# A change to a kernel

A Trainium2 kernel in raw Bass. Each change is traced through the code before it is run; then its result is given, and at the end why.

## The inputs

From the reference program:

~~~python
D_MODEL = 1024
BATCH = 1
SEQ = 512
DEPTH = 1
MIX_WIDTH = D_MODEL
CONV_WIDTH = MIX_WIDTH // 2
CONV_GROUPS = 8
CONV_K = 3
HGRN_WIDTH = MIX_WIDTH - CONV_WIDTH
HGRN_HEAD_DIM = 128
HGRN_HEADS = HGRN_WIDTH // HGRN_HEAD_DIM
CHUNK = 64
IN_COLS = 3 * CONV_WIDTH + 4 * HGRN_WIDTH
N_MEM = 256
MEM_HEADS = 4
MEM_HEAD_DIM = D_MODEL // MEM_HEADS
PEER_HEADS = 8
PEER_N_KEYS = 128
PEER_N_EXPERTS = PEER_N_KEYS * PEER_N_KEYS
PEER_DK = 128
PEER_TOPK = 16
PEER_BLOCK = 128
EPS = 1e-6
kernel_name = "hymba_conv_hgrn2_memxattn_peer"
_drawn_inputs = setup_inputs
def setup_inputs(seed: int = 0) -> dict:
    key = jax.random.key(seed)
    ks = jax.random.split(key, 24)
    f32 = jnp.float32
    L, D = DEPTH, D_MODEL
    def nrm(k, shape, scale):
        return jax.random.normal(k, shape, f32) * scale
    def gain(k, shape):
        return 1.0 + 0.02 * jax.random.normal(k, shape, f32)
    return {
        "x": jax.random.normal(ks[0], (BATCH, SEQ, D), f32),
        "mem": jax.random.normal(ks[1], (BATCH, N_MEM, D), f32),
        "mix_norm_w": gain(ks[2], (L, D)),
        "w_in": nrm(ks[3], (L, D, IN_COLS), D ** -0.5),
        "conv_w": nrm(ks[4], (L, CONV_K, CONV_WIDTH), CONV_K ** -0.5),
        "conv_norm_w": gain(ks[5], (L, CONV_WIDTH)),
        "hgrn_lb_logits": 0.1 * jax.random.normal(ks[6], (L + 1, HGRN_WIDTH), f32),
        "hgrn_norm_w": gain(ks[7], (L, HGRN_WIDTH)),
        "w_out": nrm(ks[8], (L, MIX_WIDTH, D), MIX_WIDTH ** -0.5),
        "xattn_norm_w": gain(ks[9], (L, D)),
        "mem_norm_w": gain(ks[10], (L, D)),
        "wq_mem": nrm(ks[11], (L, D, D), D ** -0.5),
        "wkv_mem": nrm(ks[12], (L, D, 2 * D), D ** -0.5),
        "wo_mem": nrm(ks[13], (L, D, D), D ** -0.5),
        "ffn_norm_w": gain(ks[14], (L, D)),
        "peer_w_query": nrm(ks[15], (L, D, PEER_HEADS * 2 * PEER_DK), D ** -0.5),
        "peer_sub_keys": nrm(ks[16], (L, PEER_HEADS, 2, PEER_N_KEYS, PEER_DK), PEER_DK ** -0.5),
        "peer_down": nrm(ks[17], (L, PEER_N_EXPERTS, D), D ** -0.5),
        "peer_up": nrm(ks[18], (L, PEER_N_EXPERTS, D), 0.5),
        "final_norm_w": gain(ks[19], (D,)),
    }
def setup_inputs(seed=0):
    import zlib
    import numpy as np
    out = dict(_drawn_inputs(seed))
    spreads = {}
    factors = {'hgrn_lb_logits': 4.178,
     'hgrn_norm_w': 3.102,
     'xattn_norm_w': 6.272,
     'mem_norm_w': 5.1,
     'final_norm_w': 8.062,
     'ffn_norm_w': 7.712}
    for name, (base, spread) in spreads.items():
        noise = np.random.default_rng([zlib.crc32(name.encode()), seed]).standard_normal(out[name].shape)
        drawn = base * np.exp(spread * noise) if base else spread * noise
        out[name] = __import__('jax').numpy.asarray(drawn.astype(out[name].dtype))
    for name, factor in factors.items():
        out[name] = (out[name] * factor).astype(out[name].dtype)
    return out
~~~

## The kernel

This version passes the check below. Parts that the changes do not touch are left out, as marked.

~~~python
from contextlib import ExitStack
import concourse.bass as bass
from concourse import mybir
F32 = mybir.dt.float32
F32R = mybir.dt.float32r
U32 = mybir.dt.uint32
ALU = mybir.AluOpType
ACT = mybir.ActivationFunctionType
AX_X = mybir.AxisListType.X
P = 128
D = 1024
KC = D // P
SEQ = 512
NT = SEQ // P
# ... lines 15 to 19 left out
CH = 64
NCH = SEQ // CH
MH = 4
DH = D // MH
PH = 8
NK = 128
TK = 16
NEG = -3.0e38
EPS = 1e-6
RING = 4
FRONT = 84
RAW0, RAW = 68, 16
USED = FRONT + RAW
ST = NT - 1
# ... lines 34 to 41 stand in the diff
HOTS = 3
PER_GROUP = 6
GROUPS = STEPS // PER_GROUP
DURING = AHEAD + PER_GROUP * GROUPS
DCH = DN // CH
# ... lines 47 to 61 stand in the diff
    ctx = ExitStack()
    with ctx:
        def sem(name):
            return ctx.enter_context(nc.semaphore(name))
        KB = 256
        with ExitStack() as over:
            def aliased(name, kb, shape, now):
                if kb > now:
                    over.enter_context(nc.sbuf_tensor(f"pad{kb}", [P, (kb - now) * KB], F32))
                return over.enter_context(nc.sbuf_tensor(name, [P] + shape, F32R))
            w_low = aliased("w_low", 28, [RING, D], 0)
            w_hi = aliased("w_high", 44, [RING, D], 44)
            hT_half = [aliased("hT_high", 60, [KC, SEQ], 60), aliased("hT_low", 76, [KC, SEQ], 76)]
            up_lo = aliased("up_low", 92, [4, D], 92)
            up_hi = aliased("up_high", 140, [4, D], 108)
            wgt_half = [aliased("wgt_high", 172, [4, DN], 156), aliased("wgt_low", 180, [4, DN], 178)]
            memT_half = [aliased("memT_high", 188, [KC, NM], 186), aliased("memT_low", 196, [KC, NM], 196)]
# ... lines 79 to 85 stand in the diff
            a = where[:, int(kb * KB):int(kb * KB) + n]
            if len(dims) == 2:
                return a.rearrange("p (a b) -> p a b", a=dims[0])
            if len(dims) == 3:
                return a.rearrange("p (a b c) -> p a b c", a=dims[0], b=dims[1])
            return a
        x = at(0, NT * D, NT, D)
        vec = at(16, NV)
        ident = at(16.5, P)
        ones = at(17, P)
        iota = at(17.5, P)
# ... lines 97 to 107 left out
        ring = at(28, RING * D, RING, D)
        hn = at(92, NT * D, NT, D)
# ... lines 110 to 120 left out
        S = at(92, HH * NCH * P, HH, NCH, P)
# ... lines 122 to 129 left out
        score = at(140, NT * 16 * NK, NT, 16 * NK)
        keysT = at(172, 16 * NK, 16, NK)
        class TopK:
            def __init__(self, lists, small):
# ... lines 134 to 140 left out
                self.posf = at(small + 4.5, 2 * PH * TK, 2, PH, TK)
                self.ebest = at(small + 5.5, PH * TK, PH, TK)
                self.hk = at(small + 6, 3 * P, 3, P)
        dense_k, sparse_k = TopK(108, 124), TopK(184, 92)
# ... lines 145 to 151 stand in the diff
        rows_b = [at(116 + 4 * j, D) for j in range(RING_B)]
        rows_c = [at(28 + 4 * j, D) if j < 4 else at(60 + 4 * j, D) for j in range(RING_C)]
        h_row = psum[:, 6:8, :].rearrange("p a b -> p (a b)")
        fin_out = at(60, NT * D, NT, D)
        iota_ps = psum[:, 3, 0:P]
# ... lines 157 to 162 stand in the diff
        gates = [at(116 + 6 * q, DCH * GT * CH, DCH, GT * CH) for q in range(4)]
        hidr = at(196, 4 * DN, 4, DN)
        ld_mem, ld_vec, ld_fin, ld_keys = (sem(n) for n in ("ld_mem", "ld_vec", "ld_fin", "ld_keys"))
        ld_x = [sem(f"ld_x{t}") for t in range(NT)]
        wt = [sem(f"weight_slot{s}") for s in range(RING)]
        block_used = sem("block_used")
        high_ready = sem("high_ready")
        low_ready = sem("low_ready")
        ld_ffn, h_row_ready, idx_ready = sem("ld_ffn"), sem("h_row_ready"), sem("idx_ready")
        ld_a = [sem(f"ld_down_rows_a{j}") for j in range(RING_A)]
        ld_b = [sem(f"ld_down_rows_b{j}") for j in range(RING_B)]
        ld_c = [sem(f"ld_up_rows{j}") for j in range(RING_C)]
        dot_done, gel3_ready, sparse_added = sem("dot_done"), sem("gel3_ready"), sem("sparse_added")
        up_high, up_low = sem("up_high"), sem("up_low")
        consts = sem("consts")
        class Norm:
            def __init__(self, name, src, dst, hT, tiles, gain, col, banks):
                self.src, self.dst, self.hT, self.tiles, self.gain, self.col, self.banks = src, dst, hT, tiles, gain, col, banks
                self.root, self.h, self.tr, self.high, self.ready = (
                    sem(f"{name}_{s}") for s in ("root", "h", "transposed", "high", "ready"))
# ... lines 183 to 185 left out
        ffnn = Norm("ffn", x, hn, hT_half, DT, V_FFN, 12, (4, 5, 6, 7))
# ... lines 187 to 189 left out
        bank_free = sem("bank_free")
        i_out, k_out, v_out = sem("i_out"), sem("k_out"), sem("v_out")
        i_done, v_done = sem("i_done"), sem("v_done")
        lb_diff, lb_exp = sem("lb_diff"), sem("lb_exp")
        fg_ready, logf_ready, G_ready, expG_ready, qk_ready = (
            sem(n) for n in ("fg_ready", "logf_ready", "G_ready", "expG_ready", "qk_ready"))
        conv_y, conv_sq, conv_sum, conv_root = (sem(n) for n in ("conv_y", "conv_sq", "conv_sum", "conv_root"))
        a_zero = sem("a_zero")
        ke_tr, ke_out, a_done, a_ready = (sem(n) for n in ("ke_tr", "ke_out", "a_done", "a_ready"))
        u_done, s_ready, o_done, o_sq, o_sum, o_root = (
            sem(n) for n in ("u_done", "s_ready", "o_done", "o_sq", "o_sum", "o_root"))
        mix_done, x_mixed = sem("mix_done"), sem("x_mixed")
        q_out, sc_done, sc_max, sc_exp, p_ready, p_tr, pT_out, ao_done, ao_out = (
            sem(n) for n in ("q_out", "sc_done", "sc_max", "sc_exp", "p_ready", "p_tr", "pT_out", "ao_done", "ao_out"))
        att_done, x_att = sem("att_done"), sem("x_att")
        qp_out, pk_done, pk_out = sem("qp_out"), sem("pk_done"), sem("pk_out")
        qs_out, ks_done, ks_out = sem("qs_out"), sem("ks_done"), sem("ks_out")
# ... lines 207 to 212 stand in the diff
        ld_hid = [sem(f"ld_hid{s}") for s in range(4)]
        hid_stored = [sem(f"hid_stored{s}") for s in range(2)]
        gelu_out, w_raw, w_high, w_ready, up_done, out_done, x_added = (
            sem(n) for n in ("gelu_out", "w_raw", "w_high", "w_ready", "up_done", "out_done", "x_added"))
        ao_high, y_ready = sem("ao_high"), sem("y_ready")
        fin_root, fin_y, out_stored = (sem(n) for n in ("fin_root", "fin_y", "out_stored"))
        dve_step, act_step, pool_step = sem("dve_step"), sem("act_step"), sem("pool_step")
        class Steps:
            def __init__(self, eng, own):
                self.eng, self.own, self.n = eng, own, 0
            def put(self, ins):
                ins.then_inc(self.own, 1)
                self.n += 1
            def end(self):
                self.eng.wait_ge(self.own, self.n)
# ... lines 228 to 232 left out
        def _(sp):
            def load_block(b, s):
                sp.dma_start(ring[:, s, :], front_w[bass.ds(b, 1)].rearrange("b p n -> (b p) n")).then_inc(wt[s], 16)
            def load_down(i, s):
                sp.dma_start(ring[:, s, :], down_in[bass.ds(i, 1)].rearrange("b p n -> (b p) n")).then_inc(wt[s], 16)
            for s in range(RING):
                sp.wait_ge(ld_x[1 + 2 * (s // 2)], 16)
                load_block(s, s)
            sp.dma_start(mem, mem_in.rearrange("(t p) d -> p t d", p=P)).then_inc(ld_mem, 16)
            sp.dma_start(fin_w, final_in.to_broadcast([P, D])).then_inc(ld_fin, 16)
            with sp.Fori(1, FRONT // RING) as r:
                for s in range(RING):
                    sp.wait_ge(block_used, r * RING + (s + 1 - RING))
                    load_block(r * RING + s, s)
            with sp.Fori(FRONT // RING, USED // RING) as r:
                for s in range(RING):
                    sp.wait_ge(block_used, r * RING + (s + 1 - RING))
                    load_block(r * RING + (s - RAW), s)
            with sp.Fori(0, NK // RING) as r:
                for s in range(RING):
                    sp.wait_ge(block_used, r * RING + (USED + s + 1 - RING))
                    load_down(r * RING + s, s)
            def load_up(i, s):
                sp.dma_start(uraw[:, s, :], up_in[bass.ds(i, 1)].rearrange("b p n -> (b p) n")).then_inc(ld_up[s], 16)
# ... lines 257 to 263 stand in the diff
            for u in range(4):
# ... lines 265 to 271 stand in the diff
                sp.wait_ge(hid_stored[s], 16 * (SPILL // 2))
            for u in range(4, KEEP):
                if u % 4 == 0:
                    if u > 4:
                        sp.wait_ge(w_raw, u - 4)
                    load_gates(block_of(u + 2 * GT), (u // 4 + 2) % 4)
                sp.wait_ge(up_done, u - 3)
                load_up(block_of(u), u % 4)
            def next_block(u, i, s, quad=True):
                if s % 4 == 0 and quad:
                    sp.wait_ge(w_raw, u - 4)
                    load_gates(i + 2 * GT, (s // 4 + 2) % 4)
                sp.wait_ge(w_raw, u - 3)
                load_hid(i, s % 4)
                sp.wait_ge(up_done, u - 3)
# ... lines 287 to 292 left out
            for n, t in enumerate(TILES_LAST):
                sp.wait_ge(fin_y, n + 1)
                sp.dma_start(out[t * P:(t + 1) * P, :], fin_out[:, t, :]).then_inc(out_stored, 16)
            sp.wait_ge(out_stored, 16 * NT)
        @block.gpsimd
        def _(pool):
# ... lines 299 to 321 left out
            def down_row(k):
                if k < DOTS_A:
                    slot, landed, ring, ahead = k % RING_A, ld_a, rows_a, RING_A
                else:
# ... lines 326 to 333 stand in the diff
                low(FRONT + i, i % 4)
                if i == FIRST_GATHER:
                    pool.wait_ge(idx_ready, 1)
                    while k < RING_A:
                        down_row(k)
                        k += 1
# ... lines 340 to 357 stand in the diff
                if k >= RING_C:
                    pool.wait_ge(sparse_added, k - RING_C + 1)
                nc.gpsimd.indirect_dma_start(rows_c[k % RING_C], None, up_rows,
                                             bass.IndirectOffsetOnAxis(idx3[:, k:k + 1].bitcast(U32), 0))\
                    .then_inc(ld_c[k % RING_C], 16)
        @block.scalar
        def _(act):
# ... lines 365 to 367 left out
            act.sem_inc(bank_free, 4)
            act.sem_inc(gelu_out, 2)
            act.sem_inc(gate_out, 3)
# ... lines 371 to 374 left out
            def root(u, t, n):
# ... lines 376 to 378 left out
                nc.scalar.activation(rs[:, cols], ms[:, cols], ACT.Exp, scale=-0.5).then_inc(u.root, 1)
# ... lines 380 to 385 left out
            def norm_high(u, chunks=range(KC)):
                for k in chunks:
                    act.wait_ge(u.tr, k + 1)
                    nc.scalar.activation(u.hT[0][:, k, 0:u.tiles * P], psum[:, u.banks[k % 4], 0:u.tiles * P], ACT.Copy,
                                         scale=vec[:, u.gain + k:u.gain + k + 1]).then_inc(u.high, 1)
            def high(b, s, landed):
                act.wait_ge(wt[s], landed)
                nc.scalar.activation(w_hi[:, s, :], ring[:, s, :], ACT.Copy).then_inc(high_ready, 1)
# ... lines 394 to 505 left out
            def attention_exp(h):
                act.wait_ge(sc_max, h + 1)
                for t in range(NT):
                    bank = 2 * ((h + 1) % 2) + t // 2
                    nc.scalar.activation(prob[:, h % 2, t, :], psum[:, bank, (t % 2) * NM:(t % 2 + 1) * NM], ACT.Exp,
                                         scale=DH ** -0.5, bias=nmx[:, 4 * (h % 2) + t:4 * (h % 2) + t + 1],
                                         accum_out=den[:, 4 * (h % 2) + t:4 * (h % 2) + t + 1]).then_inc(sc_exp, 1)
            attention_exp(0)
            for h in range(MH):
# ... lines 515 to 519 left out
                for c in range(2):
                    act.wait_ge(ao_done, 2 * h + c + 1)
                    nc.scalar.activation(hT_half[0][:, 2 * h + c, :], psum[:, 6 + c, :], ACT.Copy).then_inc(ao_high, 1)
            act.dma_start(keysT, keys_in).then_inc(ld_keys, 16)
            act.dma_start(ffn_row, ffn_in.to_broadcast([P, D])).then_inc(ld_ffn, 16)
# ... lines 525 to 531 left out
            for k in range(KC):
                act.wait_ge(ffns.tr, k // 4 + 1)
                nc.scalar.activation(hT_s[:, k, :], psum[:, k // 4, k % 4 * P:(k % 4 + 1) * P], ACT.Copy,
                                     scale=vec[:, V_FFN + k:V_FFN + k + 1]).then_inc(ffns.ready, 1)
# ... lines 536 to 539 left out
            def sparse_query_out(g):
                act.wait_ge(block_used, RAW0 + 4 * g + 4)
                nc.scalar.activation(qpT_s[:, 4 * g:4 * g + 4, :], psum[:, 2 + g % 2, :].rearrange("p (a b) -> p a b", a=4),
                                     ACT.Copy).then_inc(qs_out, 1)
            sparse_query_out(0)
            sparse_query_out(1)
            norm_high(ffnn, range(0, 4))
            sparse_query_out(2)
            norm_high(ffnn, range(4, KC))
# ... lines 549 to 554 stand in the diff
                act.wait_ge(block_used, used)
                nc.scalar.activation(qpT[:, bass.ds(j, 1), :], psum[:, 4 + s:5 + s, 0:DN], ACT.Copy).then_inc(qp_out, 1)
            query_out(0, 0, 16 * (FRONT // 4 + 1), FRONT + 1)
            for g in range(4):
                act.wait_ge(ks_done, g + 1)
                nc.scalar.activation(score[:, ST, g * 512:(g + 1) * 512], psum[:, g % 3, :], ACT.Copy).then_inc(ks_out, 1)
# ... lines 561 to 565 left out
            for j in range(12, 16):
                query_out(j, j % 4, 16 * ((FRONT + j + 2) // 4 + 1), FRONT + j + 1)
                if j == 13:
                    act.wait_ge(best_ready, 1)
                    nc.scalar.activation(sparse_k.ebest, sparse_k.ebest, ACT.Exp).then_inc(e_ready, 1)
# ... lines 571 to 573 left out
                    .then_inc(pk_out, 1)
            def early(i, s, landed, used, slot_free, done):
                act.wait_ge(block_used, used - 2)
                high(None, (s + 2) % 4, landed)
# ... lines 578 to 584 stand in the diff
            def early_at(i):
                early(i, i % 4, 16 * ((USED + i + 2) // 4 + 1), USED + i + 1, 16 * (i // 2) if i > 1 else None, i + 3)
            def early_tiles(i0, i1):
                with act.Fori(i0 // 4, i1 // 4) as r:
# ... lines 589 to 594 stand in the diff
                early_tiles(TURN_AT[n - 1] if n else 4, EXP_AT[n])
# ... lines 596 to 607 stand in the diff
                    act.wait_ge(gate_done, m + 1)
                    nc.scalar.activation(
                        stage[:, c % 2, :, m % 16 * 4:(m % 16 + 1) * 4],
                        psum[:, m % 3, :].rearrange("p (n i) -> p i n", n=4), ACT.Copy).then_inc(gate_out, 1)
                if k == CH // TB - 1:
# ... lines 613 to 633 stand in the diff
                weight_high(s, s)
            with act.Fori(1, NK // 4) as r:
                for s in range(4):
                    act.wait_ge(up_done, r * 4 + (s - 3))
# ... lines 638 to 640 left out
            for n, t in enumerate(TILES_LAST):
                if t == ST:
                    act.wait_ge(sparse_added, SLOTS)
# ... lines 644 to 647 left out
                nc.scalar.activation(rs[:, t:t + 1], ms[:, t:t + 1], ACT.Exp, scale=-0.5).then_inc(fin_root, 1)
        @block.vector
        def _(dve):
# ... lines 651 to 714 left out
            def states(h):
                dve.wait_ge(u_done, h + 1)
                for n in range(NCH - 1):
# ... lines 718 to 720 left out
                    else:
                        ins = nc.vector.scalar_tensor_tensor(S[:, h, n + 1, :], S[:, h, n, :], decay[:, h, n:n + 1], u,
# ... lines 723 to 779 left out
            def attended(h):
                for c in range(2):
                    dve.wait_ge(ao_high, 2 * h + c + 1)
                    nc.vector.tensor_tensor(hT_half[1][:, 2 * h + c, :], psum[:, 6 + c, :],
                                            hT_half[0][:, 2 * h + c, :].bitcast(F32), ALU.subtract).then_inc(ao_out, 1)
# ... lines 785 to 802 left out
            def dots(first, count):
                for k in range(first, first + count):
                    if k < DOTS_A:
                        slot, landed, ring, n = k % RING_A, ld_a, rows_a, k // RING_A
# ... lines 807 to 814 stand in the diff
                    step.put(nc.vector.max(vals[:, 0:8], values))
                k = dots(k, between[0])
                step.end()
# ... lines 818 to 824 left out
                k = dots(k, between[2])
                step.end()
                for values, vals, index in lists:
                    step.put(nc.vector.max_index(index[:, 8:16], vals[:, 8:16], values))
# ... lines 829 to 835 stand in the diff
                half = u.top.rearrange("p (h q) k -> p h q k", q=2)
                step(nc.vector.tensor_tensor(
                    u.cand.rearrange("p h (a b) -> p h a b", a=TK),
                    half[:, :, 0, :].rearrange("p h (a b) -> p h a b", b=1).to_broadcast([P, PH, TK, TK]),
                    half[:, :, 1, :].rearrange("p h (a b) -> p h a b", a=1).to_broadcast([P, PH, TK, TK]), ALU.add))
                k = top16([(u.cand[:, h, :], u.best[:, h, :], u.pos[:, h, :].bitcast(U32)) for h in range(PH)], k, between_cand)
                nc.vector.tensor_tensor(u.ebest, u.best, u.best[:, :, 0:1].to_broadcast([P, PH, TK]), ALU.subtract)\
                    .then_inc(best_ready, 1)
                step(nc.vector.tensor_scalar(u.posd.bitcast(U32), u.pos.bitcast(U32), 4, None, ALU.logical_shift_right))
                step(nc.vector.tensor_copy(u.posf[:, 0], u.posd.bitcast(U32)))
                step(nc.vector.tensor_scalar(u.posd.bitcast(U32), u.pos.bitcast(U32), TK - 1, None, ALU.bitwise_and))
                step(nc.vector.tensor_copy(u.posf[:, 1], u.posd.bitcast(U32)))
                halff = topf.rearrange("p (h q) k -> p h q k", q=2)
                if hk_free:
                    dve.wait_ge(hk_tr, hk_free)
                for q in range(2):
                    step.put(nc.vector.tensor_tensor(
                        u.onehot.rearrange("p h (k a) -> p (h k) a", a=TK),
                        u.posf[:, q].rearrange("p h (k b) -> p (h k) b", b=1).to_broadcast([P, PH * TK, TK]),
                        iota_ps[:, 0:TK].rearrange("p (b a) -> p b a", b=1).to_broadcast([P, PH * TK, TK]), ALU.is_equal))
                    k = dots(k, 1 if between_hot > 3 * q else 0)
                    step.end()
                    step.put(nc.vector.tensor_tensor(
                        u.onehot.rearrange("p h (k a) -> p h k a", a=TK),
                        u.onehot.rearrange("p h (k a) -> p h k a", a=TK),
# ... lines 861 to 867 stand in the diff
                return k
            def gates_of(u, dst, exps):
                dve.wait_ge(e_ready, exps)
                step(nc.vector.tensor_reduce(esum[:, 0:PH], u.ebest, AX_X, ALU.add))
                step(nc.vector.reciprocal(esum[:, 8:16], esum[:, 0:8]))
                return nc.vector.tensor_tensor(dst.rearrange("p (h k) -> p h k", k=TK), u.ebest,
                                               esum[:, 8:16].rearrange("p (h k) -> p h k", k=1).to_broadcast([P, PH, TK]),
                                               ALU.mult)
# ... lines 876 to 912 stand in the diff
                                        ALU.subtract).then_inc(up_low, 1)
            def sparse_up(k, s, landed, added):
                dve.wait_ge(ld_c[s], landed)
                if added is not None:
                    dve.wait_ge(sparse_added, added)
                nc.vector.scalar_tensor_tensor(x[:, ST, :], rows_c[s], w3[:, bass.ds(k, 1)], x[:, ST, :],
                                               ALU.mult, ALU.add).then_inc(sparse_added, 1)
            def weigh(i, s, quad, gate_landed, landed, kept_hid=None):
                dve.wait_ge(ld_gate[quad], gate_landed)
                if kept_hid is None:
                    dve.wait_ge(ld_hid[s % 4], landed)
                else:
                    dve.wait_ge(gelu_out, landed)
                nc.vector.tensor_tensor(
                    wraw[:, s % 4, :].rearrange("p (c n) -> p c n", n=CH),
                    (hidr[:, s % 4, :] if kept_hid is None else kept_hid).rearrange("p (c n) -> p c n", n=CH),
                    gates[quad][:, :, (s % 4) * CH:(s % 4 + 1) * CH], ALU.mult).then_inc(w_raw, 1)
# ... lines 930 to 967 left out
        def _(pe):
# ... lines 969 to 990 left out
            def columns(b, s, rhs, n, bank):
                pe.wait_ge(low_ready, b + 1)
                for k in range(KC):
                    ins = three(psum[:, bank, 0:n], [w[:, s % 4, k * P:(k + 1) * P] for w in w_half],
                                [r[:, k, 0:n] for r in rhs], k == 0, k == KC - 1)
                ins.then_inc(block_used, 1)
# ... lines 997 to 1007 left out
            def rows(b, lhs, banks, k0, tile_done=None, order=None):
# ... lines 1009 to 1142 left out
            def scores(h):
# ... lines 1144 to 1195 left out
            pe.wait_ge(ffnn.ready, KC)
# ... lines 1197 to 1213 left out
            for c in range(4 * DT):
# ... lines 1215 to 1217 left out
                    pe.wait_ge(pk_out, c - 1 if c >= 10 else c - 3)
                for hp in range(4 * g, 4 * g + 4):
                    ins = nc.tensor.matmul(psum[:, PB[c], hp % 4 * NK:(hp % 4 + 1) * NK], qpT[:, hp, t * P:(t + 1) * P],
                                           keysT[:, hp, :], start=True, stop=True)
# ... lines 1222 to 1230 stand in the diff
                        ins = nc.tensor.matmul(psum[:, (2 * h + m) % 3, j % 4 * P:(j % 4 + 1) * P],
                                               hot[:, h % HOTS, 1, j * P:(j + 1) * P], hot[:, h % HOTS, 0, j * P:(j + 1) * P],
                                               start=True, stop=True)
                    ins.then_inc(gate_done, 1)
            def second_product(i, s, first=False, last=False):
                pe.wait_ge(up_low, i + 1)
                pe.wait_ge(w_ready, i + 1)
                for o in range(2 * DT):
                    if first and o in (4, 5):
                        pe.wait_ge(gelu_out, NK - 1 + o - 4 + 1)
                    ins = three(psum[:, o, :], [w[:, s, (o // 2) * P:(o // 2 + 1) * P] for w in wgt_half],
                                [u[:, s, (o % 2) * 512:(o % 2 + 1) * 512] for u in up_half], first, last)
                    if last:
                        ins.then_inc(out_done, 1)
# ... lines 1245 to 1264 stand in the diff
            pe.wait_ge(gate_out, 2 * STEPS + 3)
            second_product(0, 0, first=True)
            for s in range(1, 4):
# ... lines 1268 to 1273 left out
def kernel(**inputs):
# ... lines 1275 to 1298 left out
    arrays = {
# ... lines 1300 to 1302 left out
        "down_in": down, "down_rows": i["peer_down"][0], "up_in": i["peer_up"][0].reshape(NK, P, D)}
    arrays = {k: np.ascontiguousarray(v) for k, v in arrays.items()}
    nc = bacc.Bacc("TRN2", target_bir_lowering=False, num_devices=1)
# ... lines 1306 to 1312 stand in the diff
~~~

## The check

Each version is built for the chip and then run in the instruction-level simulator with its race detector on. The run must end, and the outputs must be finite and agree with the reference within bounds. A version can fail by a data race, a semaphore race, a deadlock, NaN or inf, wrong values, a read of memory that it has not written, or a refusal by the build. The simulator fills memory that was never written with NaN and refuses most reads of bytes that still belong to an earlier tile.

## Change 1, to the kernel above

~~~diff
--- before.py
+++ after.py
@@ -34,8 +34,9 @@
 DT = NT - 1
 DN = DT * P
 TILES_LAST = (ST, 0, 1, 2)
-EXP_AT = (16, 36, 56)
-TURN_AT = (20, 40, 60)
+CHOSEN = (DT - 1, 0, 1)
+EXP_AT = (16, 40, 64)
+TURN_AT = (24, 48, 68)
 AHEAD = TURN_AT[-1]
 TB = 8
 STEPS = DN // TB
@@ -47,15 +48,36 @@
 GT = 4
 SLOTS = PH * TK
 RING_A, RING_B, RING_C = 5, 4, 8
-DOTS_SCORES = ((2, 2, 2, 2),) * 3
-DOTS_CAND = (1, 1, 1, 1)
-DOTS_HOT = (6, 6, 6)
-DOTS_A = 54
-DOTS_STEP = (2, 1, 2, 1, 2, 1)
-DOTS_B = GROUPS * sum(DOTS_STEP)
+EDGE = 32
+PARTS = P // EDGE
+EDGE_SLOTS = SLOTS // PARTS
+DE = DN - EDGE
+E0 = P - EDGE
+ROWS = SLOTS + EDGE_SLOTS
+DOTS_SCORES = (3, 2, 2, 2)
+DOTS_CAND = (1, 1, 1, 2)
+DOTS_HOT = 6
+DOTS_CHOICES = 60
+DOTS_A = 65
+DOTS_STEP = (2, 1, 2, 1, 2, 2)
+FIRST_EDGE = 32
+TAIL = 3
+EDGE_GELU, EDGE_GATE, EDGE_TURN = 16, 19, 24
 FIRST_GATHER = 0
 KEEP = 16
 SPILL = NK - KEEP
+def row_stream():
+    stream, own, edge = [], 0, 0
+    for k in range(ROWS):
+        if edge < EDGE_SLOTS and k >= FIRST_EDGE and (k % 2 == 0 or k >= DOTS_A):
+            stream.append((True, edge))
+            edge += 1
+        else:
+            stream.append((False, own))
+            own += 1
+    return stream
+STREAM = row_stream()
+EDGE_DONE = max(k for k in range(ROWS) if STREAM[k][0]) + 1
 V_MIX, V_CONV, V_HGRN, V_LB0, V_LB1, V_ATT, V_MEM, V_FFN, V_CW = 0, 8, 12, 16, 20, 24, 32, 40, 48
 NV = V_CW + 3 * CC
 def build(nc, x_in, mem_in, vecs_in, final_in, ffn_in, front_w, keys_in, down_in, down_rows, up_in, out, gate_dram, hid_dram):
@@ -79,7 +101,7 @@
             w_half, up_half = (w_hi, w_low), (up_hi, up_lo)
         kept = ctx.enter_context(nc.sbuf_tensor("kept", [P, 44 * KB], F32))
         ctx.enter_context(nc.sbuf_tensor("under_w", [P, 16 * KB], F32))
-        arena = ctx.enter_context(nc.sbuf_tensor("arena", [P, 146 * KB], F32))
+        arena = ctx.enter_context(nc.sbuf_tensor("arena", [P, 37776], F32))
         psum = ctx.enter_context(nc.psum_tensor("psum", [P, 8, 512], F32))
         def at(kb, n, *dims):
             where, kb = (kept, kb) if kb < 44 else (arena, kb - 60)
@@ -145,7 +167,14 @@
         hk = dense_k.hk
         esum = at(27.75, 16)
         hkT = at(132, 3 * DN, 3, DN)
-        hid = [at(138, DN), at(204, DN)]
+        hk_last = at(136.5, 3 * P, 3, P)
+        hid = [at(138, DE), at(204, DE)]
+        idx_last = at(139.5, SLOTS)
+        edge_idx, edge_dot, edge_gel = (at(206 + 0.125 * j, EDGE_SLOTS) for j in range(3))
+        edge_back = at(206.5, SLOTS)
+        edge_h = at(60, KC * SEQ, KC, SEQ)[:, :, DN:SEQ]
+        tail_neg = at(207, DN // TB * TAIL, DN // TB, TAIL)
+        tail_off = at(26, TAIL * P, TAIL, P)
         idx3, gate3, dot3, gel3, w3 = (at(23.5 + 0.5 * j, SLOTS) for j in range(5))
         ffn_row = at(180, D)
         rows_a = [at(184 + 4 * j, D) for j in range(RING_A)]
@@ -157,6 +186,7 @@
         topf = psum[:, 1, 0:16 * TK].rearrange("p (a b) -> p a b", a=16)
         hot = at(92, HOTS * 2 * TB * P, HOTS, 2, TB * P)
         stage = at(140, 2 * P * CH, 2, P, CH)
+        hid_ones = [at(156, 10 * DN, 10, DN), at(186, 6 * DN, 6, DN), at(196, 4 * DN, 4, DN)]
         hid_kept = [at(156 + 1.5 * j if j < 10 else 186 + 1.5 * (j - 10), DN) for j in range(KEEP)]
         uraw = at(92, 4 * D, 4, D)
         wraw = at(108, 4 * DN, 4, DN)
@@ -207,6 +237,7 @@
         best_ready, e_ready, hk_ready, hk_tr, hkT_out = (
             sem(n) for n in ("best_ready", "e_ready", "hk_ready", "hk_tr", "hkT_out"))
         hot_ready, gate_done, gate_out = (sem(n) for n in ("hot_ready", "gate_done", "gate_out"))
+        hot_tail, edge_moved = sem("hot_tail"), sem("edge_moved")
         stored = [sem(f"gates_stored{s}") for s in range(2)]
         ld_up = [sem(f"ld_up{s}") for s in range(4)]
         ld_gate = [sem(f"ld_gate{s}") for s in range(4)]
@@ -257,7 +288,7 @@
             def load_gates(i, s):
                 sp.dma_start(gates[s], gate_dram[:, :, bass.ds(i * CH, GT * CH)]).then_inc(ld_gate[s], 16)
             def load_hid(i, s):
-                sp.dma_start(hidr[:, s, :], hid_dram[bass.ds(i, 1)].rearrange("b p n -> (b p) n")).then_inc(ld_hid[s], 16)
+                sp.dma_start(hidr[:, s, 0:DE], hid_dram[bass.ds(i, 1)].rearrange("b p n -> (b p) n")).then_inc(ld_hid[s], 16)
             def block_of(u):
                 return u + SPILL if u < KEEP else u - KEEP
             sp.wait_ge(gate_done, 2 * STEPS)
@@ -265,7 +296,7 @@
                 load_up(block_of(u), u)
             for s in range(2):
                 sp.wait_ge(stored[s], 16 * (DCH // 2))
-            sp.wait_ge(dot_done, SLOTS)
+            sp.wait_ge(dot_done, ROWS)
             for q in range(3):
                 load_gates(block_of(q * GT), q)
             for s in range(2):
@@ -326,8 +357,11 @@
                     slot, landed, ring, ahead = (k - DOTS_A) % RING_B, ld_b, rows_b, RING_B
                 if k - ahead >= (0 if k < DOTS_A else DOTS_A):
                     pool.wait_ge(dot_done, k - ahead + 1)
-                nc.gpsimd.indirect_dma_start(ring[slot], None, down_rows,
-                                             bass.IndirectOffsetOnAxis(idx3[:, k:k + 1].bitcast(U32), 0))\
+                edge, j = STREAM[k]
+                if edge and j == 0:
+                    pool.wait_ge(edge_moved, 2 * 16 * PARTS)
+                nc.gpsimd.indirect_dma_start(ring[slot], None, down_rows, bass.IndirectOffsetOnAxis(
+                    (edge_idx if edge else idx3)[:, j:j + 1].bitcast(U32), 0))\
                     .then_inc(landed[slot], 16)
             k = 0
             for i in range(AHEAD + 2):
@@ -340,18 +374,18 @@
                 while k < DOTS_A and i > FIRST_GATHER and (k - RING_A) * (AHEAD - 4 - FIRST_GATHER) < (i - FIRST_GATHER - 1) * (DOTS_A - RING_A):
                     down_row(k)
                     k += 1
-            pool.wait_ge(hk_ready, DT)
-            pool.wait_ge(hk_tr, DT)
+            pool.wait_ge(hk_ready, DT - 1)
+            pool.wait_ge(hk_tr, DT - 1)
             while k < DOTS_A + RING_B:
                 down_row(k)
                 k += 1
             for i in range(AHEAD + 2, NK):
                 low(FRONT + i, i % 4)
                 for _ in range(DOTS_STEP[i % PER_GROUP] if i < DURING else 2):
-                    if k < SLOTS:
+                    if k < ROWS:
                         down_row(k)
                         k += 1
-            assert k == SLOTS
+            assert k == ROWS
             up_rows = up_in.rearrange("b p n -> (b p) n")
             pool.wait_ge(block_used, USED + NK)
             for k in range(SLOTS):
@@ -549,6 +583,10 @@
             for s in range(2):
                 high(None, s, 16 * (FRONT // 4 + 1))
             sparse_query_out(3)
+            act.wait_ge(ffnn.h, DT)
+            for q in range(PARTS):
+                act.dma_start(edge_h[q * EDGE:(q + 1) * EDGE], hn[E0:P, DT - 1, :].rearrange("p (k n) -> p k n", k=KC))\
+                    .then_inc(edge_moved, 16)
             def query_out(j, s, landed, used):
                 act.wait_ge(block_used, used - 2)
                 high(None, (s + 2) % 4, landed)
@@ -578,7 +616,7 @@
                 act.wait_ge(block_used, used)
                 if slot_free is not None:
                     act.wait_ge(hid_stored[s % 2], slot_free)
-                nc.scalar.activation(hid[s % 2], psum[:, 4 + s % 2, 0:DN], ACT.Gelu).then_inc(gelu_out, 1)
+                nc.scalar.activation(hid[s % 2], psum[:, 4 + s % 2, 0:DE], ACT.Gelu).then_inc(gelu_out, 1)
                 act.wait_ge(gelu_out, done)
                 act.dma_start(hid_dram[bass.ds(i, 1)].rearrange("b p n -> (b p) n"), hid[s % 2])\
                     .then_inc(hid_stored[s % 2], 16)
@@ -589,6 +627,13 @@
                     for s in range(4):
                         early(r * 4 + s, s, r * 16 + 16 * ((USED + s + 2) // 4 + 1), r * 4 + (USED + s + 1),
                               r * 32 + 16 * (s // 2), r * 4 + (s + 3))
+            def turned_out(t, turned):
+                rows = turned.rearrange("p (a b) -> p a b", a=3)
+                step.put(nc.scalar.activation(tail_neg[:, t * P // TB:(t + 1) * P // TB, :],
+                                              rows[:, 2, :].rearrange("p (g e) -> p g e", e=TB)[:, :, TB - TAIL:TB],
+                                              ACT.Copy, scale=-1.0))
+                step.end()
+                nc.scalar.activation(hkT[:, :, t * P:(t + 1) * P], rows, ACT.Copy).then_inc(hkT_out, 1)
             for i in range(4):
                 early_at(i)
             for n in range(DT):
@@ -596,12 +641,60 @@
                 act.wait_ge(best_ready, n + 2)
                 nc.scalar.activation(dense_k.ebest, dense_k.ebest, ACT.Exp).then_inc(e_ready, 1)
                 early_tiles(EXP_AT[n], TURN_AT[n])
-                act.wait_ge(hk_tr, n + 1)
-                nc.scalar.activation(hkT[:, :, n * P:(n + 1) * P], psum[:, 0, 0:3 * P].rearrange("p (a b) -> p a b", a=3), ACT.Copy)\
-                    .then_inc(hkT_out, 1)
+                if n == 0:
+                    act.wait_ge(idx_ready, 2)
+                    for q in range(PARTS):
+                        act.dma_start(edge_idx[q * EDGE:(q + 1) * EDGE, :],
+                                      idx_last[E0:P, q * EDGE_SLOTS:(q + 1) * EDGE_SLOTS]).then_inc(edge_moved, 16)
+                else:
+                    act.wait_ge(hk_tr, n)
+                    turned_out(CHOSEN[n], psum[:, 0, 0:3 * P])
+            def hot_tails(n, s):
+                if n:
+                    act.wait_ge(hot_tail, n)
+                step.end()
+                for e in range(TAIL):
+                    t = n * TB + TB - TAIL + e
+                    step.put(nc.scalar.activation(tail_off[:, e, :], iota, ACT.Abs, scale=-1.0, bias=hkT[:, 1, t:t + 1]))
+                step.end()
+                for e in range(TAIL):
+                    j = TB - TAIL + e
+                    t = n * TB + j
+                    ins = nc.scalar.activation(hot[:, s, 1, j * P:(j + 1) * P], tail_off[:, e, :], ACT.Relu,
+                                               scale=tail_neg[:, n, e:e + 1], bias=hkT[:, 2, t:t + 1])
+                    if e < TAIL - 1:
+                        step.put(ins)
+                ins.then_inc(hot_tail, 1)
+            def keep(i):
+                j = i - SPILL
+                if j == 0:
+                    act.wait_ge(stored[0], 16 * (DCH // 2))
+                if j == 10:
+                    act.wait_ge(stored[1], 16 * (DCH // 2))
+                if i + 2 < NK:
+                    act.wait_ge(block_used, USED + i - 1)
+                    high(None, (i + 2) % 4, 16 * ((USED + i + 2) // 4 + 1))
+                act.wait_ge(block_used, USED + i + 1)
+                nc.scalar.activation(hid_kept[j][:, 0:DE], psum[:, 4 + i % 2, 0:DE], ACT.Gelu).then_inc(gelu_out, 1)
+            act.wait_ge(hkT_out, DT - 1)
+            for n in range(HOTS):
+                hot_tails(n, n)
             for n in range(STEPS):
                 c, k = n // (CH // TB), n % (CH // TB)
-                early_at(AHEAD + n)
+                if n == EDGE_GELU:
+                    act.wait_ge(dot_done, EDGE_DONE)
+                    step(nc.scalar.activation(edge_gel, edge_dot, ACT.Gelu))
+                    for q in range(PARTS):
+                        act.dma_start(edge_back[E0:P, q * EDGE_SLOTS:(q + 1) * EDGE_SLOTS],
+                                      edge_gel[q * EDGE:(q + 1) * EDGE, :]).then_inc(edge_moved, 16)
+                if n == EDGE_TURN:
+                    act.wait_ge(hk_tr, DT)
+                    turned_out(CHOSEN[0], psum[:, 3, P:4 * P])
+                    act.wait_ge(hkT_out, DT)
+                if AHEAD + n < SPILL:
+                    early_at(AHEAD + n)
+                else:
+                    keep(AHEAD + n)
                 if k == 0 and c >= 2:
                     act.wait_ge(stored[c % 2], 16 * (c // 2))
                 for m in (2 * n, 2 * n + 1):
@@ -613,21 +706,13 @@
                     act.wait_ge(gate_out, 2 * (n + 1) + 3)
                     act.dma_start(gate_dram[:, c, :], stage[:, c % 2].rearrange("p i n -> p (i n)"))\
                         .then_inc(stored[c % 2], 16)
-            early_tiles(DURING, SPILL)
-            for j in range(KEEP):
-                i = SPILL + j
-                if j == 0:
-                    act.wait_ge(stored[0], 16 * (DCH // 2))
-                if j == 10:
-                    act.wait_ge(stored[1], 16 * (DCH // 2))
-                if i + 2 < NK:
-                    act.wait_ge(block_used, USED + i - 1)
-                    high(None, (i + 2) % 4, 16 * ((USED + i + 2) // 4 + 1))
-                act.wait_ge(block_used, USED + i + 1)
-                nc.scalar.activation(hid_kept[j], psum[:, 4 + i % 2, 0:DN], ACT.Gelu).then_inc(gelu_out, 1)
+                if n + HOTS < STEPS:
+                    hot_tails(n + HOTS, n % HOTS)
+            for i in range(max(DURING, SPILL), NK):
+                keep(i)
                 if i >= NK - 3:
                     high_up(i - NK + 3, i - NK + 3, 16)
-            act.wait_ge(dot_done, SLOTS)
+            act.wait_ge(dot_done, ROWS)
             nc.scalar.activation(gel3, dot3, ACT.Gelu).then_inc(gel3_ready, 1)
             high_up(3, 3, 16)
             for s in range(4):
@@ -807,8 +892,15 @@
                     else:
                         slot, landed, ring, n = (k - DOTS_A) % RING_B, ld_b, rows_b, (k - DOTS_A) // RING_B
                     dve.wait_ge(landed[slot], 16 * (n + 1))
-                    nc.vector.tensor_tensor_reduce(ring[slot], ring[slot], h_row, 1.0, 0.0, ALU.mult, ALU.add,
-                                                   dot3[:, k:k + 1]).then_inc(dot_done, 1)
+                    edge, j = STREAM[k]
+                    if edge:
+                        row = ring[slot].rearrange("p (k n) -> p k n", k=KC)
+                        ins = nc.vector.tensor_tensor_reduce(row, row, edge_h, 1.0, 0.0, ALU.mult, ALU.add,
+                                                             edge_dot[:, j:j + 1])
+                    else:
+                        ins = nc.vector.tensor_tensor_reduce(ring[slot], ring[slot], h_row, 1.0, 0.0, ALU.mult, ALU.add,
+                                                             dot3[:, j:j + 1])
+                    ins.then_inc(dot_done, 1)
                 return first + count
             def top16(lists, k, between):
                 for values, vals, index in lists:
@@ -829,7 +921,7 @@
                 k = dots(k, between[3])
                 step.end()
                 return k
-            def choose(scores, u, k, between_scores, between_cand, between_hot, hk_free):
+            def choose(scores, u, k, between_scores, between_cand, between_hot, hk, hk_free):
                 k = top16([(scores[:, j * NK:(j + 1) * NK], u.top[:, j, :], u.topi[:, j, :].bitcast(U32)) for j in range(16)],
                           k, between_scores)
                 step(nc.vector.tensor_copy(topf, u.topi.bitcast(U32)))
@@ -861,7 +953,7 @@
                         halff[:, :, q, :].rearrange("p h (b a) -> p h b a", b=1).to_broadcast([P, PH, TK, TK]), ALU.mult))
                     k = dots(k, 1 if between_hot > 3 * q + 1 else 0)
                     step.end()
-                    step.put(nc.vector.tensor_reduce(u.hk[:, q, :], u.onehot.rearrange("p h (k a) -> p (h k) a", a=TK),
+                    step.put(nc.vector.tensor_reduce(hk[:, q, :], u.onehot.rearrange("p h (k a) -> p (h k) a", a=TK),
                                                      AX_X, ALU.add))
                     k = dots(k, 1 if between_hot > 3 * q + 2 else 0)
                     step.end()
@@ -876,37 +968,55 @@
             dve.wait_ge(qs_out, 4)
             step(nc.vector.tensor_copy(iota_ps, iota))
             dve.wait_ge(ks_out, 4)
-            choose(score[:, ST, :], sparse_k, 0, (0, 0, 0, 0), (0, 0, 0, 0), 0, 0)
+            choose(score[:, ST, :], sparse_k, 0, (0, 0, 0, 0), (0, 0, 0, 0), 0, sparse_k.hk, 0)
             nc.vector.scalar_tensor_tensor(idx3.bitcast(U32), sparse_k.hk[:, 0, :], float(NK), sparse_k.hk[:, 1, :],
                                            ALU.mult, ALU.add).then_inc(idx_ready, 1)
             step(gates_of(sparse_k, gate3, 1))
             dve.wait_ge(ld_ffn, 16)
             dve.wait_ge(qp_out, 16)
             step(nc.vector.tensor_tensor(h_row, hn[:, ST, :], ffn_row, ALU.mult))
+            dve.wait_ge(edge_moved, 16 * PARTS)
+            step(nc.vector.tensor_tensor(edge_h, edge_h, ffn_row.rearrange("p (k n) -> p k n", k=KC), ALU.mult))
             dve.wait_ge(pk_out, 4 * DT)
             kd = 0
-            for n in range(DT):
-                kd = choose(score[:, n, :], dense_k, kd, DOTS_SCORES[n], DOTS_CAND, DOTS_HOT[n], n)
-                gates_of(dense_k, hk[:, 2, :], n + 2).then_inc(hk_ready, 1)
-            assert kd == DOTS_A
+            for n, t in enumerate(CHOSEN):
+                kd = choose(score[:, t, :], dense_k, kd, DOTS_SCORES, DOTS_CAND, DOTS_HOT, hk if n else hk_last, max(n - 1, 0))
+                if n:
+                    gates_of(dense_k, hk[:, 2, :], n + 2).then_inc(hk_ready, 1)
+                else:
+                    nc.vector.scalar_tensor_tensor(idx_last.bitcast(U32), hk_last[:, 0, :], float(NK), hk_last[:, 1, :],
+                                                   ALU.mult, ALU.add).then_inc(idx_ready, 1)
+                    step(gates_of(dense_k, hk_last[:, 2, :], n + 2))
+            assert kd == DOTS_CHOICES
+            kd = dots(kd, DOTS_A - DOTS_CHOICES)
             def hots(n, s):
                 nc.vector.tensor_tensor(
                     hot[:, s, 0, :].rearrange("p (n j) -> p n j", n=TB),
                     hkT[:, 0, n * TB:(n + 1) * TB].rearrange("p (n j) -> p n j", j=1).to_broadcast([P, TB, P]),
                     iota_ps.rearrange("p (n j) -> p n j", n=1).to_broadcast([P, TB, P]),
                     ALU.is_equal)
-                for j in range(n * TB, (n + 1) * TB):
+                for j in range(n * TB, (n + 1) * TB - TAIL):
                     ins = nc.vector.tensor_scalar(hot[:, s, 1, j % TB * P:(j % TB + 1) * P], iota_ps, hkT[:, 1, j:j + 1],
                                                   hkT[:, 2, j:j + 1], ALU.is_equal, ALU.mult)
                 ins.then_inc(hot_ready, 1)
             for n in range(STEPS):
                 if n == 0:
+                    dve.wait_ge(hkT_out, DT - 1)
+                if n == EDGE_GATE:
+                    dve.wait_ge(edge_moved, 3 * 16 * PARTS)
+                    nc.vector.tensor_tensor(hk_last[E0:P, 2, :], hk_last[E0:P, 2, :], edge_back[E0:P, :], ALU.mult)\
+                        .then_inc(hk_ready, 1)
+                if n == CHOSEN[0] * P // TB:
                     dve.wait_ge(hkT_out, DT)
                 if n >= HOTS:
                     dve.wait_ge(gate_done, 2 * (n + 1 - HOTS))
                 hots(n, n % HOTS)
                 kd = dots(kd, DOTS_STEP[n % PER_GROUP])
-            kd = dots(kd, SLOTS - kd)
+            kd = dots(kd, ROWS - kd)
+            for s in range(2):
+                dve.wait_ge(stored[s], 16 * (DCH // 2))
+            for ones_of in hid_ones:
+                step(nc.vector.memset(ones_of[:, :, DE:DN], 1.0))
             def low_up(i, s):
                 dve.wait_ge(up_high, i + 1)
                 nc.vector.tensor_tensor(up_lo[:, s, :], uraw[:, s, :], up_hi[:, s, :].bitcast(F32),
@@ -1222,9 +1332,10 @@
                 ins.then_inc(pk_done, 1)
             def first_product(i, s):
                 pe.wait_ge(gelu_out, i + 1)
-                columns(i + FRONT, s, hT_half, DN, 4 + s % 2)
+                columns(i + FRONT, s, hT_half, DE, 4 + s % 2)
             def gate_step(n, h):
                 pe.wait_ge(hot_ready, n + 1)
+                pe.wait_ge(hot_tail, n + 1)
                 for m in range(2):
                     pe.wait_ge(gate_out, n * 2 + (m + 1))
                     for j in range(4 * m, 4 * m + 4):
@@ -1245,20 +1356,27 @@
                 if not last:
                     ins.then_inc(up_done, 1)
             pe.wait_ge(pk_out, 8)
-            for n in range(DT):
-                with pe.Fori(TURN_AT[n - 1] // 4 if n else 0, TURN_AT[n] // 4) as r:
-                    for s in range(4):
-                        first_product(r * 4 + s, s)
-                pe.wait_ge(hk_ready, n + 1)
-                if n:
-                    pe.wait_ge(hkT_out, n)
+            def turn_chosen(n, where, bank, col):
+                pe.wait_ge(hk_ready, n)
                 for j in range(3):
-                    ins = nc.tensor.transpose(psum[:, 0, j * P:(j + 1) * P], hk[:, j, :], ident)
+                    ins = nc.tensor.transpose(psum[:, bank, col + j * P:col + (j + 1) * P], where[:, j, :], ident)
                 ins.then_inc(hk_tr, 1)
-            with pe.Fori(0, STEPS // 12) as r:
-                for h in range(12):
-                    first_product(r * 12 + (AHEAD + h), h % 4)
-                    gate_step(r * 12 + h, h)
+            with pe.Fori(0, TURN_AT[1] // 4) as r:
+                for s in range(4):
+                    first_product(r * 4 + s, s)
+            turn_chosen(1, hk, 0, 0)
+            with pe.Fori(TURN_AT[1] // 4, TURN_AT[2] // 4) as r:
+                for s in range(4):
+                    first_product(r * 4 + s, s)
+            pe.wait_ge(hkT_out, 1)
+            turn_chosen(2, hk, 0, 0)
+            for half in range(2):
+                if half:
+                    turn_chosen(3, hk_last, 3, P)
+                with pe.Fori(half * EDGE_TURN // 12, (half + 1) * EDGE_TURN // 12) as r:
+                    for h in range(12):
+                        first_product(r * 12 + (AHEAD + h), h % 4)
+                        gate_step(r * 12 + h, h)
             with pe.Fori(DURING // 4, NK // 4) as r:
                 for s in range(4):
                     first_product(r * 4 + s, s)
@@ -1306,7 +1424,7 @@
     args = [nc.dram_tensor(k, v.shape, mybir.dt.from_np(v.dtype), kind="ExternalInput").ap() for k, v in arrays.items()]
     args.append(nc.dram_tensor("out", (SEQ, D), F32, kind="ExternalOutput").ap())
     args.append(nc.dram_tensor("gate_dram", (P, DCH, NK * CH), F32, kind="Internal").ap())
-    args.append(nc.dram_tensor("hid_dram", (NK, P, DN), F32, kind="Internal").ap())
+    args.append(nc.dram_tensor("hid_dram", (NK, P, DE), F32, kind="Internal").ap())
     build(nc, *args)
     r = run_bass_kernel_spmd(nc, [arrays], core_ids=[0])
     return r.results[0]["out"].reshape(1, SEQ, D)
~~~

### Trace

1. Hunks in order.
   - Constants: CHOSEN=(2,0,1), TURN_AT=(24,48,68), edge constants (EDGE=32, DE=352, E0=96, ROWS=160), and `row_stream`.
   - Arena grows to 37776 floats.
   - New buffers: `hk_last`, `idx_last`, `edge_*`, `tail_neg`, `tail_off`, and the `hid_ones` views. `hid` narrows to DE.
   - New semaphores: `hot_tail` and `edge_moved`.
   - SP: `load_hid` takes 0:DE and waits for ROWS dots.
   - Pool: gathers follow STREAM.
   - ACT: edge DMAs, `turned_out`, `hot_tails`, `keep` merged into the step loop.
   - DVE: edge dots, `choose` with a target `hk`, hots lose three columns, memsets of 1.0.
   - PE: DE columns, `turn_chosen`, the third turn into bank 3.
   - DRAM: `hid_dram` narrows to DE.

2. Space. 44*1024 + 16*1024 + 37776*4 = 61440 + 151104 = 212544 bytes. 224 KiB less 16 KiB is about 208 KiB, so a few hundred bytes remain. `tail_neg` starts at (207-60)*256 = 37632 and holds 48*3 = 144 floats, ending at 37776 exactly. `hkT` ends at 136.5, `hk_last` at 138, `hid[0]` at 139.375 and `idx_last` at 140. `hid[1]` ends at 205.375, below `edge_idx` at 206. `tail_off` covers 26 to 27.5, before `esum` at 27.75 and after `w3`, which ends at 26. Other names at 26 would be in omitted lines.

3. Stream. Edge rows are k=32,34,...,64 (17 of them), then 65..79 (15), so EDGE_DONE=80. Each choose takes 9+5+6=20 dots, three take 60, and five more make 65=DOTS_A. The steps add 8*10 to give 145, and the last call adds 15 to give 160. Pool reaches 65, then 69, then 69+77=146 by i=115, then 160. Both asserts hold.

4. Can the choices deadlock? The first `best_ready` needs 14 dots. ACT has made high blocks up to 17, and Pool at i=17 has issued rows 0..19. The second needs 34 dots; Pool at i=41 has issued 43 rows. The third needs 54; Pool at i=65 has all 65. Row 32 waits `edge_moved` 128 at i=30. ACT issues those DMAs after tile 23, once `idx_ready` is 2, and that needs 20 dots out of 28 issued rows. No cycle appears.

5. Step loop. ACT at n=16 waits for 80 dots; DVE has them after step 8, and Pool issues row 79 by i=76. DVE at n=19 waits `edge_moved` 192: 64 for the h copies, 64 for indices, 64 for gelu back. PE after step 23 waits `hk_ready` 3, which DVE gives at n=19. ACT at n=24 waits `hk_tr` 3. ACT through step 23 leaves enough `gate_out` (51) and `gelu_out` for PE step 23. DVE waits `hkT_out` 3 only at n=32. The loop can proceed.

6. Edge data movement. `edge_h` replicates hn[96:128, tile 2] into four groups, after `ffnn.h` 3. Sparse small lists occupy 92..99.5, while tile 2 is at 100..104, so the source survives. `edge_idx` takes 32 slots per group, and the return to `edge_back[96:128]` mirrors it. `edge_h` uses columns 384:512 of the high hT buffer, and from then on PE reads at most 0:384 there.

7. Slots of `hot`. ACT rewrites slot n%3 after waiting gate_done 2n+2, and PE waits `hot_tail` n+1. `tail_off` reuse waits `hot_tail` n. The initial three tails land at 98.5..100, 106.5..108 and 114.5..116, after `hkT_out` 2, which follows the last dense choice and the h reads. Those are ordered.

8. `keep` and the ones. At n=44 i=112, and stored[0]=48 covers chunks 0, 2 and 4, all issued by n=39. At i=122 stored[1]=48 covers chunk 5, issued at n=47. The memsets touch only DE:DN after both waits, beside ACT's 0:DE. For tokens 352..383 hidden is thus 1.0, so the gate itself must carry gelu.

9. PSUM bank 3. `turn_chosen(3, hk_last, 3, P)` writes columns 128..511 while `iota_ps` is bank 3, columns 0..127. PE there is ordered after hots(23), but hots(24..26) need at most gate_done 48 and may read `iota_ps` meanwhile; ACT's read also overlaps. Bytes are disjoint. The Trainium skill's page "PSUM — Partial Sum Buffer" says two engines in one bank and quadrant collide even at disjoint columns. This is a possible conflict on a schedule where they meet, and it counts here only if the check works by bank.

10. Does the ACT one-hot equal the DVE one for every token? DVE gives (iota == key)*gate. ACT first writes d=|key-iota| (`ACT.Abs, scale=-1.0, bias=hkT[:, 1, t:t+1]`), then `ACT.Relu` with scale -g and bias g, i.e. relu(g*(1-d)). For g>0, d=0 gives g and d>=1 gives 0, which is right for tiles 0 and 1 and for tokens 256..351, whose g is a softmax weight.

11. Tokens 352..383: `hk_last[E0:P, 2, :] * edge_back[E0:P, :]` makes g = weight*gelu(dot), which is negative for every negative dot not deep in the tail. `turned_out(CHOSEN[0], ...)` copies that g to `hkT` row 2 and -g to `tail_neg`. Steps n=44..47 take e=0..2, e.g. t=44*8+5=357. With g=-0.01: d=0 gives relu(-0.01)=0 instead of -0.01; d=1 gives 0; d=61 gives relu(-0.01*-60)=0.6 instead of 0. A slot fills most of its 128 key columns with positive junk of size |g|*(d-1).

12. Size. Dots have spread near 7.7 from the `ffn_norm_w` factor, so many of the 128 slots per token fall in (-3,0), where gelu reaches about -0.17. Weights are about 1/16 or larger. The junk enters whole rows of the gate matrix, unscaled because hidden is 1.0, for 12 tokens (357..359, 365..367, 373..375, 381..383). It sums up-rows of scale 0.5 over about a hundred wrong experts per slot. The final norm keeps it finite but cannot remove it.

13. Weighing. The sign fault is met on every schedule and far exceeds rounding. The bank 3 overlap would be reported earlier if the detector works by bank and the accesses are deemed unordered, but it depends on that. No deadlock, space fault or unwritten read was found in printed lines. The forecast is finite, wrong values.

Verdict before the run: it gives wrong values (chance of passing: 6 in 100).

### Result

The version failed with a data race.

~~~text
PsumBankConflict: PSUM bank conflict (core 0): PE WRITE(psum) and the earlier DVE READ(psum) both use PSUM bank 3, partitions 0-31, and nothing orders them: the earlier instruction is DVE instruction #1117 and engine PE is only synchronized with DVE instructions through #1107.
Prior Instruction I-5914 : DVE TensorScalarPtr out=[dt.float32@arena_set+9728:[[37776, 128], [1, 128]]] in=[dt.float32@psum_set+1536:[[4096, 128], [1, 128]], dt.float32@arena_set+19012:[[37776, 128], [1, 1]], dt.float32@arena_set+19396:[[37776, 128], [1, 1]]] op0=AluOpType.is_equal reverse0=False op1=AluOpType.mult reverse1=False apply_transpose=False is_tensor_scalar_addr=False is_scalar_tensor_tensor=False is_tensor_tensor_scan=False negate_second_output=False  update:S[hot_ready]++1
Current Instruction I-10102 :  PE Matmult wait:S[hk_ready]>=3 out=[dt.float32@psum_set+1664:[[4096, 128], [1, 128]]] in=[dt.float32@kept_set+4224:[[11264, 128], [1, 128]], dt.float32@arena_set+19584:[[37776, 128], [1, 128]]] start_tensor_calc=True stop_tensor_calc=True is_transpose=True tile_size=(128, 128) tile_position=(0, 0) 
~~~

## Trying a fix

Step 9 named this: the third `turn_chosen` writes bank 3 while `hots(24)` (DVE #1117, token 196) reads `iota_ps`; PE knows DVE only through #1107. `hots` must leave bank 3, and SBUF `iota` needs no handshake. Step 11's negative gates in ACT's `Relu` tails need DVE from step 44.

~~~diff
--- before.py
+++ after.py
@@ -653,4 +653,7 @@
                 if n:
                     act.wait_ge(hot_tail, n)
+                if n >= DE // TB:
+                    act.sem_inc(hot_tail, 1)
+                    return
                 step.end()
                 for e in range(TAIL):
@@ -994,8 +997,8 @@
                     hot[:, s, 0, :].rearrange("p (n j) -> p n j", n=TB),
                     hkT[:, 0, n * TB:(n + 1) * TB].rearrange("p (n j) -> p n j", j=1).to_broadcast([P, TB, P]),
-                    iota_ps.rearrange("p (n j) -> p n j", n=1).to_broadcast([P, TB, P]),
+                    iota.rearrange("p (n j) -> p n j", n=1).to_broadcast([P, TB, P]),
                     ALU.is_equal)
-                for j in range(n * TB, (n + 1) * TB - TAIL):
-                    ins = nc.vector.tensor_scalar(hot[:, s, 1, j % TB * P:(j % TB + 1) * P], iota_ps, hkT[:, 1, j:j + 1],
+                for j in range(n * TB, (n + 1) * TB - (TAIL if n < DE // TB else 0)):
+                    ins = nc.vector.tensor_scalar(hot[:, s, 1, j % TB * P:(j % TB + 1) * P], iota, hkT[:, 1, j:j + 1],
                                                   hkT[:, 2, j:j + 1], ALU.is_equal, ALU.mult)
                 ins.then_inc(hot_ready, 1)
~~~

After the choices DVE no longer touches bank 3, so PE's turn and ACT's read meet no DVE access. Steps 44 to 47 use `is_equal` and `mult`, which keep negative gates. ACT still counts `hot_tail` to 48, each bare increment following a wait for the previous one, and DVE's slot reuse is ordered through `gate_done`. No space is added. The remaining risk is a later fault in `keep`, the memsets or a left-out line. Chance of passing: 80 in 100.

The patched version passed the check.

The run confirms a version with both mends; it does not show that either was needed or enough alone, and it was not run on a chip. The patch cures the bank conflict by taking the read out of bank 3, without a new wait. The try's "`hots` must leave bank 3" is too strong: by the rule, waits that order every such read before or after the turn's write and ACT's read of it would also do; no such version was run. It gives up ACT's part of steps 44 to 47: DVE makes those 12 columns again. The forecast's "DVE no longer touches bank 3" is shown only for the `hots` loop: later reads of `second_product`'s output lie in left-out lines.

## Why change 1 failed

The deciding rule, in the message and in the Trainium skill's page "PSUM — Partial Sum Buffer", is that two engines may not meet in one bank and quadrant, even at disjoint columns. Before the change all three turns went to bank 0, so no turn met the DVE reads of `iota_ps`. On a chip an actual overlap raises `PSUM_COLLISION` and can corrupt the DVE read; no chip run is shown.

The trace in hindsight. Step 9 reached the exact pair, including `hots(24..26)`, but left it at "it counts here only if the check works by bank". Step 13 then ranked it below the sign fault. The cited page gives the bank and quadrant rule, and the printed waits, `hot_ready` 24 and `hk_ready` 3 against `gate_done` 44, leave the pair unordered whatever the timing. Wrong values show only at the comparison, so the conflict came first.

The sign fault of steps 10 to 12 follows from the code, but no run met it: the failing version stopped earlier, and the patched version already had DVE make those columns. Step 12's "about 1/16 or larger" is unfounded: each head's 16 weights only average 1/16, and some can be smaller. The recounts of space, rows and stores in steps 2 to 5 and 8 hold.

To carry over. When a change places a new PE result in the spare columns of a PSUM bank, list every other engine's accesses to that bank in the same quadrants and find, for each, the wait that orders it before or after the write. Disjoint columns do not separate them, and an unordered pair is a race to be ranked before wrong values, which show only at the comparison.
